# A change to a kernel

A Trainium2 kernel in raw Bass. Each change is traced through the code before it is run; then its result is given, and at the end why.

## The inputs

From the reference program:

~~~python
D_MODEL = 1024
BATCH = 1
SEQ = 512
DEPTH = 1
PLE_DIM = 256
EPS = 1e-6
GLA_HEADS = 4
GLA_DK = D_MODEL // 2 // GLA_HEADS
GLA_DV = D_MODEL // GLA_HEADS
GLA_RANK = 16
GLA_TAU = 16.0
GLA_CHUNK = 64
GLA_QK_W = GLA_HEADS * GLA_DK
GLA_V_W = GLA_HEADS * GLA_DV
ATT_GROUPS = ((128, 1), (512, 4), (2048, 16))
ATT_HEADS_PER_GROUP = 4
ATT_HEAD_DIM = 128
N_ATT_GROUPS = len(ATT_GROUPS)
N_ATT_HEADS = N_ATT_GROUPS * ATT_HEADS_PER_GROUP
ATT_W = ATT_HEADS_PER_GROUP * ATT_HEAD_DIM
ATT_BLOCK = 128
REL_BUCKETS = 32
REL_MAX_DIST = 2048
D_FF = 4 * D_MODEL
NEG_INF = -1e30
SPLIT_SIZES = (GLA_QK_W, GLA_QK_W, GLA_V_W, GLA_V_W, GLA_RANK,
               N_ATT_GROUPS * 3 * ATT_W, 2 * D_MODEL)
IN_COLS = sum(SPLIT_SIZES)
DEPTH_2 = 2
CHUNK = 64
A_HEADS = 4
A_WIDTH = D_MODEL
A_HEAD_DIM = A_WIDTH // A_HEADS
CONV_WIDTH = 4
B_HEADS = 8
B_WIDTH = D_MODEL
B_HEAD_DIM = B_WIDTH // B_HEADS
SB_BLOCK = 128
POOL_WINDOWS = (2, 4, 8, 16)
C_GROUPS = len(POOL_WINDOWS)
def setup_inputs(seed=0):
    out = dict(first_inputs(seed))
    for name, value in second_inputs(seed + 1).items():
        if name != "x":
            out[name + "_2"] = value
    return out
def setup_inputs(seed=0):
    import zlib
    import numpy as np
    out = dict(_drawn_inputs(seed))
    spreads = {}
    factors = {'ln1': 2.82,
     'b_a': 2.754,
     'gla_gn': 5.937,
     'ln3': 200.0,
     'post_norm_g_2': 2.889,
     'bias_i_2': 64.0,
     'head_norm_g_2': 4.201,
     'ln2': 7.067,
     'p': 3.075,
     'w_pp': 3.098,
     'w_pg': 4.45}
    for name, (base, spread) in spreads.items():
        noise = np.random.default_rng([zlib.crc32(name.encode()), seed]).standard_normal(out[name].shape)
        drawn = base * np.exp(spread * noise) if base else spread * noise
        out[name] = __import__('jax').numpy.asarray(drawn.astype(out[name].dtype))
    for name, factor in factors.items():
        out[name] = (out[name] * factor).astype(out[name].dtype)
    return out
~~~

## The kernel

This version passes the check below. Parts that the changes do not touch are left out, as marked.

~~~python
from contextlib import ExitStack
import numpy as np
import concourse.bass as bass
from concourse import mybir
F32 = mybir.dt.float32
F32R = mybir.dt.float32r
U32 = mybir.dt.uint32
ACT = mybir.ActivationFunctionType
ALU = mybir.AluOpType
AX = mybir.AxisListType.X
P = 128
SEQ = 512
MT = SEQ // P
D = 1024
KD = D // P
NCOL = 512
# ... lines 17 to 21 left out
ATT_HEADS, HD = 4, 128
# ... lines 23 to 27 left out
SB_HEADS = 8
# ... lines 29 to 33 left out
KEYS = (2 * P, P, P)
# ... lines 35 to 37 left out
    half = REL_BUCKETS // 2
# ... lines 39 to 62 left out
    def slab(name, w, col, row=0, rows=D, banks=MT):
        slabs.append(Slab(name, [w[row + k * P:row + (k + 1) * P, col:col + NCOL] for k in range(rows // P)], banks))
# ... lines 65 to 117 left out
    for half in range(2):
# ... lines 119 to 144 left out
        s.at, s.first, s.bank0, s.used0, s.end = at, first, bank0, used0, bank0 + s.banks
# ... lines 146 to 154 left out
def two_blocks(nc, W, out):
    slabs = plan_slabs(W)
    by_name = {}
# ... lines 158 to 162 left out
    with ctx:
        def sb(name, shape, dt=F32):
            return ctx.enter_context(nc.sbuf_tensor(name, shape, dt))
        def sem(name):
            return ctx.enter_context(nc.semaphore(name))
# ... lines 168 to 192 left out
        scale = sb("scale", [P, MT])
        even_r = sb("even_r", [P, MT])
# ... lines 195 to 206 left out
        work = ctx.enter_context(nc.psum_tensor("work", [P, 4, 512], F32))
        def view(at, *shape):
            n = int(np.prod(shape))
            assert at + n <= ARENA, (at, shape)
            v = arena[:, at:at + n]
            names = "abc"[:len(shape)]
            if len(shape) == 1:
                return v
            return v.rearrange(f"p ({' '.join(names)}) -> p {' '.join(names)}", **{c: k for c, k in zip(names, shape)})
# ... lines 216 to 221 left out
        sb_r_row = nc.alloc_sbuf_tensor_at("sb_r_row", [P, SEQ], F32, offset=sel_at)
# ... lines 223 to 261 left out
        LO_END = LO_AT + LSTM_HEADS
        parts = {name: nc.alloc_sbuf_tensor_at(f"parts_{name}", [LO_END, SEQ], F32R, offset=arena_at + 4 * at)
                 for name, at in (("neg_e", 21528), ("inter", 22040))}
        if_rows = view(16400 + 8 * SEQ, SEQ)[0:2 * LSTM_HEADS, :]
# ... lines 266 to 274 stand in the diff
        PADDED = POOL_PAD + SEQ
        pool_raw, pool_sum, pooled = view(8192, 4, PADDED), view(10304, 2, PADDED), view(12800, 4, SEQ)
        diag_dram = [nc.dram_tensor(f"bias_diag{g}", (4, P * DIAG[g]), F32, kind="Internal") for g in range(3)]
        LN3, GN, HN, BA, PS, CONV_AT = 0, 8, 16, 24, 28, 44
# ... lines 279 to 283 left out
        proj_full, proj_free = sem("proj_full"), sem("proj_free")
        act_hi_ready, act_ready = sem("act_hi_ready"), sem("act_ready")
# ... lines 286 to 321 left out
        conv_tap, conv_done, conv_silu = sem("conv_tap"), sem("conv_done"), sem("conv_silu")
        qk_full, neg_e_full, inter_full, lstm_kt_full = sem("qk_full"), sem("neg_e_full"), sem("inter_full"), sem("lstm_kt_full")
        w_masked, w_ready, s_ready, q_inter = sem("w_masked"), sem("w_ready"), sem("s_ready"), sem("q_inter")
        lstm_kt_ready, lstm_upd_full, lstm_c_ready = sem("lstm_kt_ready"), sem("lstm_upd_full"), sem("lstm_c_ready")
# ... lines 326 to 331 stand in the diff
        out_full, out_squared = sem("out_full"), sem("out_squared")
        stored = sem("stored")
        def counted(fills):
            at, out_ = 0, {}
            for name, n in fills:
                out_[name] = at
                at += n
            return out_
# ... lines 340 to 347 stand in the diff
        def tile(m):
            return slice(m, m + 1)
        SUMS2_AT = {"pre0": 0, "pre1": 1}
        XN_AT = counted([("ln1", 8), ("ln2", 8), ("pre0", 8), ("pre1", 8)])
        def normed_count(name, m, b):
            return XN_AT[name] + (MT * b + m if name == "pre0" else 2 * m + b) + 1
        def end(name, which=-1):
            return by_name[name][which].end
# ... lines 356 to 361 left out
        def wait_used(eng, block):
# ... lines 363 to 365 left out
            elif s.banks and j == s.n - 1:
                eng.wait_ge(proj_full, s.end)
            else:
                eng.wait_ge(block_used, s.used0 + j + 1)
        SB_UNITS = SB_HEADS * MT
        SB_STEPS = SB_UNITS + 2
        def spread(group, n):
# ... lines 373 to 378 stand in the diff
        gla_rest_blocks = [(s, j) for s in (r0, r1) for j in range(s.n)][2:]
        gla_beside = [gla_rest_blocks[2 * n:2 * n + 2] for n in range(NCH - 1)] + [[]]
        probs_beside = spread(by_name["mix_gate"][:2], 3 * ATT_HEADS)
# ... lines 382 to 389 left out
        def _(sp):
# ... lines 391 to 408 left out
            loads = [(rows1[LN3:LN3 + 8, :], W["ln3"].rearrange("a (k p) -> (a k) p", p=P)),
# ... lines 410 to 455 left out
        def _(pool):
# ... lines 457 to 484 left out
            with pool.Fori(0, n_blocks // RING) as turn:
                for slot in range(RING):
                    pool.wait_ge(hi_ready, turn * RING + (slot + 1))
# ... lines 488 to 492 left out
        def _(act):
# ... lines 494 to 514 left out
            def bank(s, c):
                act.wait_ge(proj_full, s.bank0 + c + 1)
                return proj[:, s.phys(c), :]
            def fill_hi(pair, base, n, turn=None, gain=None, src=None, ready=None, after=0, k0=0, beside=None):
                if after:
                    act.wait_ge(proj_full, after)
                sem_, tile = (act_hi_ready, tile_of(pair)) if pair == "act" else (aux_hi_ready, tile_of(pair))
                for k in range(k0, n):
                    hi, _ = tile(k)
                    if turn is not None:
                        act.wait_ge(turned, turn + k + 1)
                        if gain is None:
                            act.copy(hi, work[:, k % 4, :]).then_inc(sem_, 1)
                        else:
                            act.activation(hi, work[:, k % 4, :], ACT.Copy, scale=cols[:, gain + k:gain + k + 1])\
                               .then_inc(sem_, 1)
                    else:
                        act.wait_ge(ready[0], ready[1](k))
                        act.copy(hi, src[:, k, :]).then_inc(sem_, 1)
                    if beside and k >= 3:
                        prepare(beside.first + beside.n + k - 2)
# ... lines 536 to 548 left out
            def half_squared(src, half, ready):
                for m in range(MT):
                    act.wait_ge(ready[0], ready[1] + m + 1)
# ... lines 552 to 564 left out
            def root_of_rest(own, col, part):
                return act.activation(root[:, own:own + 1], stat[:, col:col + 1], ACT.Sqrt, bias=root[:, part:part + 1],
                                      scale=1.0 / D)
# ... lines 568 to 573 left out
            def own_root(src, s, m):
                act.wait_ge(proj_free, s.bank0 + m + 1)
# ... lines 576 to 584 left out
            def token_hi(name, m, s=None):
                if s is not None:
                    act.wait_ge(proj_full, s.bank0 + m + 1)
                for b in range(2):
                    act.wait_ge(turned, TURN_AT[name] + 2 * m + b + 1)
# ... lines 590 to 597 left out
            act.dma_start(ln1_row[0:1, :], W["ln1"]).then_inc(ln1_row_loaded, 16)
# ... lines 599 to 615 left out
            def values_copied(i, s, m):
                act.copy(gla_v[:, m, i * NCOL:(i + 1) * NCOL], bank(s, m)).then_inc(proj_free, 1)
# ... lines 618 to 633 left out
            for pair in range(2):
                heads = slice(2 * pair, 2 * pair + 2)
                act.wait_ge(gate_done, pair + 1)
                act.activation(q_dec[:, heads, :], gla_b[:, heads, :], ACT.Exp, scale=1.0 / GLA_TAU).then_inc(gla_exp, 1)
            prepare(k0.first + 5)
            act.activation(k_in, gla_b, ACT.Exp, scale=-1.0 / GLA_TAU).then_inc(gla_exp, 1)
            act.activation(decay[:, :].rearrange("p (h c) -> p h c", h=4),
                           gla_b.rearrange("p h (c t) -> p h c t", t=CHUNK)[:, :, :, CHUNK - 1],
                           ACT.Exp, scale=1.0 / GLA_TAU).then_inc(gla_exp, 1)
            act.wait_ge(gla_rest, 1)
            act.activation(k_out, gate_l1, ACT.Exp, scale=1.0 / GLA_TAU).then_inc(gla_exp, 1)
# ... lines 645 to 662 left out
            for m in range(MT):
# ... lines 664 to 667 left out
                for s, j in gla_beside[2 * m] + gla_beside[2 * m + 1]:
                    if j == s.n - 1:
                        i = by_name["gla_r"].index(s)
                        for t in range(MT):
                            act.activation(gla_silu[:, t, i * NCOL:(i + 1) * NCOL], bank(s, t), ACT.Silu).then_inc(proj_free, 1)
# ... lines 673 to 701 left out
            def values(g):
                s = by_name[f"att_v{g}"][0]
                ahead(s)
                for m in range(MT):
                    act.copy(att_v[g][:, m, :], bank(s, m)).then_inc(proj_free, 1)
# ... lines 707 to 711 left out
            def mix_gate_out(s, i):
                for c in range(4):
                    act.activation(mix[:, 4 * i + c, :], bank(s, c), ACT.Sigmoid).then_inc(proj_free, 1)
# ... lines 715 to 743 left out
            act.dma_start(ln2_row, bass.AP(W["ln2"].tensor, 0, [[0, P], [1, D]])).then_inc(ln2_row_loaded, 16)
# ... lines 745 to 809 left out
            half_squared(x, 1, (proj_free, downs[-1].bank0)).then_inc(sums_ready, 1)
# ... lines 811 to 813 left out
            for i, s in enumerate(by_name["ple_p"]):
                for m in range(MT):
                    act.copy(ple_pp[:, m, i * NCOL:(i + 1) * NCOL], bank(s, m)).then_inc(proj_free, 1)
# ... lines 817 to 819 left out
            def embedding_gate(s, m, n):
                if n >= 4:
                    act.wait_ge(ple_done, n - 3)
                act.activation(ple_sig[:, n % 4, :], bank(s, m), ACT.Sigmoid, scale=rstd[:, m:m + 1]).then_inc(proj_free, 1)
# ... lines 824 to 861 left out
            def first_tap(n):
                for c in range(4):
                    at, i = n // 2, n % 2
                    act.wait_ge(proj_free, conv_slabs[n].bank0 + c + 1)
                    tap = CONV_AT + (CONV - 1) * 16 + 8 * at + 4 * i + c
                    act.activation((lstm_q, lstm_k)[at][:, 4 * i + c, :], conv_raw[:, c, :], ACT.Copy,
                                   scale=cols[:, tap:tap + 1]).then_inc(conv_tap, 1)
# ... lines 869 to 878 left out
            def convolved(n):
                for c in range(4):
                    act.wait_ge(conv_done, 4 * n + c + 1)
                    t = (lstm_q, lstm_k)[n // 2][:, 4 * (n % 2) + c, :]
                    act.activation(t, t, ACT.Silu).then_inc(conv_silu, 1)
            k0, k1 = by_name["lstm_k"]
# ... lines 885 to 893 left out
            act.activation(row["emt"], row["emt"], ACT.Exp, scale=-1.0).then_inc(lstm_exps, 1)
# ... lines 895 to 908 left out
            for h in range(LSTM_HEADS):
# ... lines 910 to 919 left out
                for s, j in heads_beside[h + 1]:
                    if j == s.n - 1:
                        i = by_name["lstm_v"].index(s)
                        for m in range(MT):
                            act.activation(v4[:, m, 2 * i:2 * i + 2, 0:LSTM_HD],
                                           bank(s, m).rearrange("p (h c) -> p h c", h=2), ACT.Copy,
                                           scale=even_r[:, m:m + 1]).then_inc(proj_free, 1)
            n = 0
            act.preload_act_table_set("sigmoid_and_others")
            for s in by_name["lstm_o"]:
                ahead(s)
                for m in range(MT):
                    if n >= 2:
                        act.wait_ge(lstm_gated, n - 1)
                    act.activation(gate_tmp[:, n % 2, :], bank(s, m), ACT.Sigmoid, scale=even_r[:, m:m + 1]).then_inc(proj_free, 1)
# ... lines 935 to 939 left out
            for s in by_name["lstm_z"]:
                ahead(s)
                for m in range(MT):
                    if n >= 2:
                        act.wait_ge(ya_ready, n - 1)
                    act.activation(gate_tmp[:, n % 2, :], bank(s, m), ACT.Silu, scale=even_r[:, m:m + 1]).then_inc(proj_free, 1)
                    n += 1
            ahead(by_name["sb_q"][0])
            fill_hi("aux", AUX_AT["ya"], KD, turn=TURN_AT["ya"], gain=HN, beside=by_name["sb_k"][0])
            ahead(by_name["sb_k"][0])
            ahead(by_name["sb_v"][0])
            def log_terms(u):
# ... lines 952 to 958 left out
                step(act.activation(l_, l_, ACT.Exp, scale=-1.0))
# ... lines 960 to 964 left out
            def weights_copied(u):
                nk = (u % MT + 1) * P
                act.wait_ge(sb_at_full, u + 1)
                if u >= 2:
                    act.wait_ge(sb_o_full, u - 1)
                act.copy(sb_at[:, u % 2, 0:nk], work[:, 2, 0:nk]).then_inc(sb_at_ready, 1)
            def sb_values_copied(half):
                s = by_name["sb_v"][half]
# ... lines 973 to 985 stand in the diff
                gated_ahead = 1 <= i <= SB_UNITS and any(s.name == "sb_z" and j == s.n - 1 for s, j in beside[i - 1])
                if gated_ahead:
                    weights(i - 1)
                if 2 <= i < SB_STEPS:
                    weights_copied(i - 2)
                if i < SB_UNITS:
                    log_terms(i)
                if 1 <= i <= SB_UNITS and not gated_ahead:
                    weights(i - 1)
                for s, j in [x_ for later in beside[i:i + 3] for x_ in later]:
                    prepare(s.first + j + 1)
                for s, j in beside[i]:
                    if j == s.n - 1 and s is by_name["sb_v"][1]:
# ... lines 999 to 1012 stand in the diff
            next_root(0)
            own_root(y, s, 1)
            token_hi("pre1", 0, s)
            next_root(1)
            prepare(z0.first + 2)
            token_hi("pre1", 1, s)
# ... lines 1019 to 1024 left out
            token_hi("pre1", 2, s)
            token_hi("pre1", 3, s)
            prepare(z0.first + KD)
            act.preload_act_table_set("silu_and_others")
            for i, s in enumerate(by_name["odd_z"]):
                ahead(s)
                for c in range(4):
                    act.activation(odd_z[:, 4 * i + c, :], bank(s, c), ACT.Silu).then_inc(proj_free, 1)
# ... lines 1033 to 1035 left out
            for g, s in enumerate(by_name["pool_in"]):
                ahead(s)
                for c in range(4):
                    if g:
                        act.wait_ge(pool_done, 4 * (g - 1) + c + 1)
                    act.copy(pool_raw[:, c, POOL_PAD:PADDED], bank(s, c)).then_inc(proj_free, 1)
                if g + 1 == len(POOL_WINDOWS):
                    fill_hi("act", ACT_AT["mixa"], KD, src=odd_z, after=end("pool_in"),
                            ready=(proj_free, lambda k: by_name["pool_mix"][k // 4].bank0 + k % 4 + 1))
# ... lines 1045 to 1049 left out
                for c in range(4):
# ... lines 1051 to 1053 left out
                    elif c == 1:
# ... lines 1055 to 1057 left out
            fill_hi("aux", AUX_AT["mixb"], KD, src=odd_z[:, KD:2 * KD, :], after=end("pool_mix"),
                    ready=(proj_free, lambda k: by_name["pool_mix"][2 + k // 4].bank0 + k % 4 + 1))
# ... lines 1060 to 1068 left out
            step(mean_part(slice(0, MT), slice(2 * MT, 3 * MT)))
            for m in range(MT):
                act.activation(squares[:, MT + m, :], bank(s1, m), ACT.Square, accum_out=stat[:, MT + m:MT + m + 1])\
# ... lines 1072 to 1077 left out
        def _(vec):
            steps = [0]
            def step(ins):
                steps[0] += 1
                ins.then_inc(vec_step, 1)
                vec.wait_ge(vec_step, steps[0])
# ... lines 1084 to 1089 stand in the diff
                    hi, lo = tile_of(pair)(k)
                    vec.wait_ge(hi_sem, base + k + 1)
                    v = work[:, k % 4, :] if turn else src[:, k, :]
                    if gain is None:
                        vec.tensor_tensor(lo, v, hi.bitcast(F32), ALU.subtract).then_inc(sem_, 1)
                    else:
                        vec.scalar_tensor_tensor(lo, v, cols[:, gain + k:gain + k + 1], hi.bitcast(F32),
                                                 ALU.mult, ALU.subtract).then_inc(sem_, 1)
# ... lines 1098 to 1106 left out
            def second_scale(name, which=ALL):
                vec.wait_ge(root2_ready, SUMS2_AT[name] + which.start + 1)
                second = slice(MT + which.start, MT + which.stop)
                step(vec.reciprocal(rstd[:, second], root[:, second]))
            def add_to_x(s, i, m):
                xm = x[:, m, i * NCOL:(i + 1) * NCOL]
                vec.tensor_tensor(xm, xm, bank(s, m), ALU.add).then_inc(proj_free, 1)
            def normed(name, m, src, by, gains):
                for half in range(2):
                    h_ = slice(half * NCOL, (half + 1) * NCOL)
                    vec.scalar_tensor_tensor(normed_x[name][:, m, h_], src[:, m, h_], by, gains[:, h_], ALU.mult, ALU.mult)\
                       .then_inc(x_normed, 1)
            def token_lo(name, m):
                for b in range(2):
                    k, t = slice(4 * b, 4 * b + 4), slice(m * P, (m + 1) * P)
                    vec.wait_ge(act_hi_ready, ACT_AT[name] + 2 * m + b + 1)
                    vec.tensor_tensor(act_lo[:, k, t], work[:, 2 * (m % 2) + b, :].rearrange("p (k t) -> p k t", t=P),
                                      act_hi[:, k, t].bitcast(F32), ALU.subtract).then_inc(act_ready, 1)
            def normed_ln1(m):
                step(token_scale("ln1", tile(m)))
# ... lines 1127 to 1130 left out
                    vec.scalar_tensor_tensor(normed_x["ln1"][:, m, h_], x[:, m, h_], rstd[:, m:m + 1], proj[:, 2 + half, :],
                                             ALU.mult, ALU.mult).then_inc(x_normed, 1)
# ... lines 1133 to 1217 left out
            def gla_gate(i):
                s = by_name["gla_r"][i]
                for m in range(MT):
                    vec.wait_ge(proj_free, s.bank0 + m + 1)
# ... lines 1222 to 1308 left out
            def through_gate(s, first):
                for c in range(4):
                    t = mix[:, first + c, :]
                    vec.tensor_tensor(t, t, bank(s, c), ALU.mult).then_inc(proj_free, 1)
            def mixed(s, first):
                for c in range(4):
                    t, u = mix[:, first + c, :], mix[:, KD + first + c, :]
                    vec.wait_ge(proj_free, s.bank0 + c + 1)
# ... lines 1317 to 1331 left out
                step(token_scale("ln2", tile(m)))
# ... lines 1333 to 1380 left out
            token_scale("ln3").then_inc(gate_scale_ready, 1)
            fill_lo("act", ACT_AT["ln3"], KD, turn=True, gain=LN3, k0=4)
            def embedded(i, m):
                s, n = by_name["ple_gate"][i], i * MT + m
                part = slice(i * NCOL, (i + 1) * NCOL)
                vec.wait_ge(proj_free, s.bank0 + m + 1)
# ... lines 1387 to 1390 left out
                vec.tensor_tensor(normed_x["pre0"][:, m, part], xm, even_row[:, part], ALU.mult).then_inc(x_normed, 1)
# ... lines 1392 to 1415 left out
            vec.scalar_tensor_tensor(scale[:], stat[:, ALL], EPS, scale[:], ALU.mult, ALU.add).then_inc(scale_ready, 1)
# ... lines 1417 to 1427 left out
            def raw_rows(n):
                s = (by_name["lstm_q"] + by_name["lstm_k"])[n]
                for c in range(4):
                    if n:
                        vec.wait_ge(conv_done, 4 * (n - 1) + c + 1)
                    vec.tensor_tensor(conv_raw[:, c, :], bank(s, c), even_r_row, ALU.mult).then_inc(proj_free, 1)
            def convolve(n, c):
                at, i = n // 2, n % 2
                s = (by_name["lstm_q"] + by_name["lstm_k"])[n]
                u, o_ = conv_raw[:, c, :], (lstm_q, lstm_k)[at][:, 4 * i + c, :]
                vec.wait_ge(proj_free, s.bank0 + c + 1)
# ... lines 1439 to 1525 left out
            for m in range(MT):
                for h in range(H):
                    vec.wait_ge(proj_full, core.bank0 + 4 * m + h + 1)
# ... lines 1529 to 1547 left out
            for i, s in enumerate(by_name["lstm_o"]):
                for m in range(MT):
                    vec.wait_ge(proj_free, s.bank0 + m + 1)
# ... lines 1551 to 1555 left out
            for i, s in enumerate(by_name["lstm_z"]):
                for m in range(MT):
                    vec.wait_ge(proj_free, s.bank0 + m + 1)
# ... lines 1559 to 1565 left out
            def queries(half):
                s = by_name["sb_q"][half]
                for h in range(4):
                    vec.scalar_tensor_tensor(sb_q[half][:, h, :], bank(s, h), HD ** -0.5, sb_r_row[:], ALU.mult, ALU.mult)\
                       .then_inc(proj_free, 1)
            def keys(half):
                s = by_name["sb_k"][half]
                for h in range(4):
                    vec.tensor_tensor(sb_k[half][:, h, :], bank(s, h), sb_r_row[:], ALU.mult).then_inc(proj_free, 1)
            def terms(u):
                nk = (u % MT + 1) * P
                z, l_ = work[:, u % 2, 0:nk], sb_l[:, u % 2, 0:nk]
                own = slice(nk - P, nk)
# ... lines 1579 to 1581 left out
                ones = one_col[:, 0:1].to_broadcast([P, nk])
                step(vec.tensor_tensor_scan(l_[:, ::-1], ones, l_[:, ::-1], 0.0, ALU.mult, ALU.add))
                step(vec.tensor_tensor(l_, z, l_, ALU.subtract))
                vec.tensor_tensor(l_[:, own], l_[:, own], before_neg[:], ALU.add).then_inc(sb_t, 1)
# ... lines 1586 to 1602 stand in the diff
            for i in range(SB_STEPS + 1):
                if i >= 3:
# ... lines 1605 to 1610 stand in the diff
                    if s is by_name["sb_q"][1]:
# ... lines 1612 to 1628 stand in the diff
                    vec.wait_ge(proj_free, end(first))
                vec.wait_ge(post_loaded, 32)
                s0, s1 = by_name[second]
                def added(s, i, m):
                    part = slice(i * NCOL, (i + 1) * NCOL)
                    vec.tensor_tensor(y[:, m, part], y[:, m, part], bank(s, m), ALU.add).then_inc(proj_free, 1)
                def summed(s, i, m):
                    part = slice(i * NCOL, (i + 1) * NCOL)
                    vec.wait_ge(proj_free, s.bank0 + m + 1)
                    step(vec.tensor_tensor(y_gain[:, m, part], y[:, m, part],
                                           post_row[0 if name == "post0" else 1][:, part], ALU.mult))
                def into_x(m):
                    step(token_scale(name, tile(m)))
                    for half, done in ((0, x_half), (1, x_final)):
                        h_ = slice(half * NCOL, (half + 1) * NCOL)
                        vec.scalar_tensor_tensor(x[:, m, h_], y_gain[:, m, h_], rstd[:, m:m + 1], x[:, m, h_], ALU.mult, ALU.add)\
                           .then_inc(done, 1)
                def next_normed(m):
                    second_scale("pre1", tile(m))
                    normed("pre1", m, x, rstd[:, MT + m:MT + m + 1], pre1_row)
                if name == "post1":
# ... lines 1650 to 1652 left out
                    for m in range(MT):
                        vec.wait_ge(out_squared, MT + m + 1)
                        step(vec.tensor_tensor(y_gain[:, m, NCOL:D], bank(s1, m), post_row[1][:, NCOL:D], ALU.mult))
# ... lines 1656 to 1695 left out
            for g, s in enumerate(by_name["pool_in"]):
# ... lines 1697 to 1699 left out
                for c in range(4):
                    if g and c == 3 - g:
                        pool_mixed(g - 1)
                    vec.wait_ge(proj_free, s.bank0 + c + 1)
# ... lines 1704 to 1720 left out
        def _(pe):
# ... lines 1722 to 1725 left out
            def natural(m):
                return slice(m * P, (m + 1) * P)
            def by_stride(z):
                return slice(z, SEQ, 4)
            def slab_block(s, j, kind, pair, k, tokens, wait_bank):
                slot = (s.first + j) % RING
                hi, lo = tile_of(pair)(k)
                wh, wl = w_hi[:, slot, :], w_lo[:, slot, :]
                for c in range(4):
                    if j == 0:
                        wait_bank(c)
                    f = slice(c * P, (c + 1) * P)
                    t = tokens(c)
                    a, b = ((hi[:, t], lo[:, t]), (wh, wl)) if kind == "tokens" else ((wh[:, f], wl[:, f]), (hi, lo))
                    ins = three(proj[:, c, :], *a, *b, j == 0, j == s.n - 1)
                    if j == s.n - 1:
                        ins.then_inc(proj_full, 1)
                ins if j == s.n - 1 else ins.then_inc(block_used, 1)
            def slab(s, kind, pair="act", ready=None, tokens=natural, k0=0, before=None):
                for j in range(s.n):
                    if before:
                        before(j)
                    pe.wait_ge(lo_ready, s.first + j + 1)
                    if ready:
                        pe.wait_ge(ready[0], ready[1] + k0 + j + 1)
                    def wait_bank(c):
                        if s.need[c]:
                            pe.wait_ge(proj_free, s.need[c])
                    slab_block(s, j, kind, pair, k0 + j, tokens, wait_bank)
            def slab_by_banks(s, pair, groups, before=None, tokens_ready=None, more=False):
                assert [c for group in groups for c in group] == list(range(s.banks))
                for group in groups:
                    for j in range(s.n):
# ... lines 1759 to 1764 left out
                        for c in group:
                            if j == 0 and s.need[c] and not more:
                                pe.wait_ge(proj_free, s.need[c])
                            if j == 0 and tokens_ready:
                                pe.wait_ge(act_ready, ACT_AT[tokens_ready] + 2 * (c + 1))
# ... lines 1770 to 1777 left out
            def features_by_half(s, name, before):
                for half in range(2):
                    t = slice(half * 2 * P, (half + 1) * 2 * P)
                    for j in range(s.n):
# ... lines 1782 to 1784 left out
                        if j == 0:
                            pe.wait_ge(act_ready, ACT_AT[name] + 4 * (half + 1))
# ... lines 1787 to 1797 left out
            def turn_tokens(name, m):
                for b in range(2):
                    pe.wait_ge(x_normed, normed_count(name, m, b))
                    if m >= 2:
                        pe.wait_ge(act_ready, ACT_AT[name] + 2 * (m - 2) + b + 1)
# ... lines 1803 to 1806 left out
            def slabs_of(name, kind, pair="act", ready=None, skip=0):
# ... lines 1808 to 1810 left out
                if slabs[s0.at - 1].banks % 4:
                    pe.wait_ge(proj_free, s0.bank0)
                if ready:
                    pe.wait_ge(ready[0], ready[1] + KD)
                with pe.Fori(0, len(ss)) as i:
                    for j in range(s0.n):
                        pe.wait_ge(lo_ready, i * s0.n + (s0.first + j + 1))
                        slab_block(s0, j, kind, pair, j, natural,
                                   lambda c: pe.wait_ge(proj_free, i * 4 + (s0.bank0 + c - 3)))
# ... lines 1820 to 1829 left out
            def turn_tile(src, k, ready_sem, base):
                if k >= 4:
                    pe.wait_ge(ready_sem, base + k - 3)
                for m in range(MT):
                    ins = pe.transpose(work[:, k % 4, m * P:(m + 1) * P], src[:, m, k * P:(k + 1) * P], ident[:])
                ins.then_inc(turned, 1)
            def ahead_of(tile):
                def before(k):
                    for t in range(0 if k == 0 else k + 2, min(k + 3, KD)):
                        tile(t)
                return before
            def turn(src, ready_sem, base):
                return ahead_of(lambda k: turn_tile(src, k, ready_sem, base))
            def early_tiles(name, at):
                def before(c, j):
# ... lines 1845 to 1847 left out
            def late_tiles(name, at):
                def before(half, j):
# ... lines 1850 to 1852 left out
            def ready_act(name):
                return act_ready, ACT_AT[name]
# ... lines 1855 to 1890 left out
            for h in range(GLA_HEADS):
                pe.wait_ge(proj_free, by_name["gla_k"][0].bank0 + h + 1)
# ... lines 1893 to 1895 left out
            def gla_r_block(s, j):
                pe.wait_ge(lo_ready, s.first + j + 1)
                slab_block(s, j, "tokens", "act", j, natural, lambda c: pe.wait_ge(proj_free, s.need[c]))
# ... lines 1899 to 1906 left out
            pe.wait_ge(proj_free, end("gla_v"))
# ... lines 1908 to 1937 left out
            for g in range(3):
# ... lines 1939 to 1946 left out
                for h in range(ATT_HEADS):
                    pe.wait_ge(proj_free, sk.bank0 + h + 1)
                    if g == 0 and h >= 2:
                        pe.wait_ge(biased, h - 1)
                    for z in range(4):
                        q_ = att_q[:, h, natural(z)]
                        if g == 0:
                            k0 = max(z - 1, 0) * P
                            n_ = P if z == 0 else 2 * P
                            o_ = work[:, 2 * (h % 2) + z // 2, (z % 2) * 2 * P:(z % 2) * 2 * P + n_]
# ... lines 1957 to 1978 left out
            def probs_turned(u):
                h, g = u // 3, u % 3
                pe.wait_ge(p_scaled, u + 1)
                if g == 0:
                    if h:
                        pe.wait_ge(pt_copied[2], h)
                    for at, (z, kb) in enumerate(pairs):
                        k0 = z * KEYS[0] + (0 if kb < z else P)
# ... lines 1987 to 1995 left out
            def values_weighted(u):
# ... lines 1997 to 2000 left out
                if u == 2:
                    pe.wait_ge(proj_free, end("att_v2"))
# ... lines 2003 to 2009 left out
            for u in range(12):
                if u + 1 < 12:
                    probs_turned(u + 1)
                for s, j in probs_beside[u]:
                    pe.wait_ge(lo_ready, s.first + j + 1)
                    slab_block(s, j, "features", "act", j, natural, lambda c: pe.wait_ge(proj_free, s.need[c]))
# ... lines 2016 to 2021 left out
                    turn_tile(gla_o, t, act_ready, ACT_AT["gla"])
# ... lines 2023 to 2032 left out
            features_by_half(ups[0], "ln2", late_tiles("ln2", [4, 6]))
            slab(ups[1], "features")
            down_pair(0)
            with pe.Fori(0, LOOP_TURNS) as i:
                for at, s in enumerate(LOOP_SLABS):
                    t = at // 3
                    for j in range(s.n):
# ... lines 2040 to 2042 left out
                        slab_block(s, j, "tokens" if at % 3 else "features", f"aux{(1 + t) % 2}" if at % 3 else "act", j,
                                   natural, lambda c: pe.wait_ge(proj_free, i * LOOP_BANKS + s.need[c]))
# ... lines 2045 to 2049 left out
            def turned_x(s, tiles):
                pe.wait_ge(proj_free, s.end)
                for k in tiles:
                    turn_tile(x, k, act_ready, ACT_AT["ln3"])
# ... lines 2054 to 2076 left out
            k0, k1 = by_name["lstm_k"]
            slab(k0, "features")
            pe.wait_ge(lstm_exps, 4)
            pe.wait_ge(act_ready, ACT_AT["pre0"] + KD)
# ... lines 2081 to 2088 left out
            def blocks_beside(todo, kind):
                for s, j in todo:
                    pe.wait_ge(lo_ready, s.first + j + 1)
                    slab_block(s, j, kind, "act", j, natural, lambda c: pe.wait_ge(proj_free, s.need[c]))
# ... lines 2093 to 2145 left out
            slabs_of("lstm_o", "tokens")
            slabs_of("lstm_z", "tokens")
            slab(by_name["sb_q"][0], "features")
            pe.wait_ge(ya_ready, 2 * MT)
            pe.wait_ge(lstm_c_ready, 8 * (MT - 1))
            slab(by_name["sb_k"][0], "features", before=turn(lstm_h, aux_ready, AUX_AT["ya"]))
            slab(by_name["sb_v"][0], "tokens")
            pe.wait_ge(aux_ready, AUX_AT["ya"] + KD)
            def scores(u):
                half, h, nk = u // 16, u % 16 // MT, (u % MT + 1) * P
                if u % 16 == 0:
                    pe.wait_ge(proj_free, by_name["sb_k"][half].end)
                if u >= 2:
                    pe.wait_ge(sb_t, u - 1)
                pe.matmul(work[:, u % 2, 0:nk], sb_q[half][:, h, natural(u % MT)], sb_k[half][:, h, 0:nk],
                          start=True, stop=True).then_inc(sb_z_full, 1)
            def weights_turned(u):
# ... lines 2163 to 2165 left out
                for kb in range(u % MT + 1):
                    ins = pe.transpose(work[:, 2, natural(kb)], sb_l[:, u % 2, natural(kb)], ident[:])
                ins.then_inc(sb_at_full, 1)
            def values(u):
                half, h, n_ = u // 16, u % 16 // MT, u % MT + 1
                if u % 16 == 0:
                    pe.wait_ge(proj_free, by_name["sb_v"][half].end)
                pe.wait_ge(sb_at_ready, u + 1)
# ... lines 2174 to 2202 stand in the diff
            ins_, mixes = by_name["pool_in"], by_name["pool_mix"]
            def mix_group(g):
                slab(mixes[g], "features", pair=f"aux{g % 2}", ready=(aux_ready, AUX_AT["pool"] + 4 * g))
            slab(ins_[0], "features")
            for g in range(1, len(POOL_WINDOWS)):
                slab(ins_[g], "features")
                mix_group(g - 1)
            def out_slab(s, pair, banks, free=None, ready=None, more=False):
                for j in range(s.n):
                    pe.wait_ge(lo_ready, s.first + j + 1)
                    if ready:
                        pe.wait_ge(ready[0], ready[1] + j + 1)
                    slot = (s.first + j) % RING
                    hi, lo = tile_of(pair)(j)
                    for c in range(MT):
                        if free and j == 0:
                            pe.wait_ge(proj_free, free[c])
                        t = natural(c)
# ... lines 2221 to 2227 left out
            out_slab(out0[0], "act", work, ready=ready_act("mixa"))
            mix_group(len(POOL_WINDOWS) - 1)
            out_slab(out0[1], "act", proj, free=out1[1].need)
            out_slab(out1[0], "aux", work, ready=(aux_ready, AUX_AT["mixb"]), more=True)
            slab_by_banks(out1[1], "aux", ONE_BY_ONE, more=True)
_INS = ["x", "p", "ln1", "w_in", "w_a2", "b_a", "gla_gn", "w_o_gla", "w_o_attn", "w_out", "ln2", "w_mlp1", "w_mlp2",
# ... lines 2234 to 2256 left out
~~~

## The check

Each version is built for the chip and then run in the instruction-level simulator with its race detector on. The run must end, and the outputs must be finite and agree with the reference within bounds. A version can fail by a data race, a semaphore race, a deadlock, NaN or inf, wrong values, a read of memory that it has not written, or a refusal by the build. The simulator fills memory that was never written with NaN and refuses most reads of bytes that still belong to an earlier tile. The race detector takes semaphore waits and drains, with what follows from them, as order. Queue order serves between TensorE's matmuls and transposes, except in the row-tile case below; on another engine it does not order a compute instruction's write after an earlier compute instruction's read, whatever the distance. It also counts as data races, when nothing orders them, two engines on one PSUM bank and 32-partition quadrant, reads included; two matmuls from different row tiles of one tiling mode into one bank and quadrant; and two Pool instructions in which different Q7 cores both read or both write the same 16 partitions, the cores being counted from each operand's start partition. A wait on an engine's compute instruction covers its earlier compute instructions. Most reads of SBUF or PSUM bytes last written under another tensor's name are refused, padding included.

## Change 1, to the kernel above

~~~diff
--- before.py
+++ after.py
@@ -266,9 +266,9 @@
         lstm_reset = view(21008, SEQ)
         lstm_h, gate_tmp = view(4096, MT, D), view(17408, 2, SEQ)
         sb_q, sb_k = [view(8192, 4, SEQ), view(4096, 4, SEQ)], [view(10240, 4, SEQ), view(6144, 4, SEQ)]
-        sb_v, sb_o = [view(12288, MT, SEQ), view(14336, MT, SEQ)], view(0, MT, D)
+        sb_v, sb_o = [view(12288, MT, SEQ), view(14336, MT, SEQ)], view(0, SB_HEADS, SEQ)
         sb_l, sb_at = view(16384, 2, SEQ), view(17408, 2, SEQ)
-        sb_gate = view(12288, MT, SEQ)
+        sb_gate = view(12288, 4, SEQ)
         y, y_gain = view(8192, MT, D), view(0, MT, D)
         post_row = [view(16384, D), view(17408, D)]
         odd_z = view(0, 16, SEQ)
@@ -326,6 +326,7 @@
         lstm_gated, ya_ready = sem("lstm_gated"), sem("ya_ready")
         sb_z_full, sb_abs, sb_l1, sb_t, sb_a = sem("sb_z_full"), sem("sb_abs"), sem("sb_l1"), sem("sb_t"), sem("sb_a")
         sb_at_full, sb_at_ready, sb_o_full, sb_o_copied = sem("sb_at_full"), sem("sb_at_ready"), sem("sb_o_full"), sem("sb_o_copied")
+        sb_z_scaled, sb_gate_ready = sem("sb_z_scaled"), sem("sb_gate_ready")
         yb_ready, post_loaded = sem("yb_ready"), sem("post_loaded")
         pre1_loaded = sem("pre1_loaded")
         pool_done = sem("pool_done")
@@ -340,8 +341,7 @@
         ACT_AT = counted([("ln1", 8), ("gla", 8), ("mix", 8), ("ln2", 8), ("ln3", 8), ("pre0", 8), ("yb", 8),
                           ("pre1", 8), ("mixa", 8)])
         AUX_AT = counted([("att", 4), ("mlp", 4 * (D_FF // NCOL)), ("p", 2), ("ya", 8), ("pool", 16), ("mixb", 8)])
-        TURN_AT = counted([("ln1", 8), ("gla", 8), ("ln2", 8), ("p", 2), ("ln3", 8), ("pre0", 8), ("ya", 8), ("yb", 8),
-                           ("pre1", 8)])
+        TURN_AT = counted([("ln1", 8), ("gla", 8), ("ln2", 8), ("p", 2), ("ln3", 8), ("pre0", 8), ("ya", 8), ("pre1", 8)])
         SUMS_AT = counted([("ln3", 1), ("ln_f", 1)])
         ROOT_AT = counted([("ln1", MT), ("ln2", MT), ("ln3", 1), ("ln_f", 1), ("post0", MT), ("post1", MT)])
         ALL = slice(0, MT)
@@ -373,6 +373,7 @@
             todo = [(s, j) for s in group for j in range(s.n)]
             return [todo[len(todo) * i // n:len(todo) * (i + 1) // n] for i in range(n)]
         beside = spread(slabs[by_name["sb_q"][1].at:by_name["even_out0"][1].at + 1], SB_STEPS + 1)
+        z_end = [i for i in range(SB_STEPS + 1) for s, j in beside[i] if s.name == "sb_z" and j == s.n - 1]
         heads_beside = spread(by_name["lstm_v"], LSTM_HEADS + 1)
         r0, r1 = by_name["gla_r"]
         gla_front = [(r0, 0), (r0, 1)]
@@ -973,13 +974,12 @@
                 for m in range(MT):
                     act.activation(sb_v[half][:, m, :], bank(s, m), ACT.Copy, scale=even_r[:, m:m + 1]).then_inc(proj_free, 1)
             def gates(i):
-                s = by_name["sb_z"][i]
-                act.wait_ge(sb_o_full, SB_UNITS // 2)
-                for m in range(MT):
-                    if i:
-                        act.wait_ge(yb_ready, m + 1)
-                    act.activation(sb_gate[:, m, :], bank(s, m), ACT.Silu, scale=even_r[:, m:m + 1]).then_inc(proj_free, 1)
+                for c in range(4):
+                    act.wait_ge(sb_z_scaled, 4 * i + c + 1)
+                    act.activation(sb_gate[:, c, :], sb_gate[:, c, :], ACT.Silu).then_inc(sb_gate_ready, 1)
                 act.preload_act_table_set("natural_log_exp_and_others")
+            def yb_hi(k0, n):
+                fill_hi("act", ACT_AT["yb"], n, src=sb_o, ready=(yb_ready, lambda k: k + 1), after=end("sb_z"), k0=k0)
             sb_values_copied(0)
             act.preload_act_table_set("natural_log_exp_and_others")
             for i in range(SB_STEPS + 1):
@@ -999,14 +999,15 @@
                         sb_values_copied(1)
                     elif j == s.n - 1 and s.name == "sb_z":
                         gates(by_name["sb_z"].index(s))
+                if i > z_end[1]:
+                    k = i - z_end[1] - 1
+                    yb_hi(k, k + 1)
             ahead(by_name["even_out0"][1])
-            fill_hi("act", ACT_AT["yb"], 2, turn=TURN_AT["yb"], after=end("sb_z"))
-            act.wait_ge(yb_ready, 2 * MT)
+            yb_hi(SB_STEPS - z_end[1], KD)
             for r in range(2):
                 act.dma_start(post_row[r], bass.AP(W["post_norm_g_2"].tensor, r * D, [[0, P], [1, D]]))\
                    .then_inc(post_loaded, 16)
             act.dma_start(pre1_row, bass.AP(W["pre_norm_g_2"].tensor, D, [[0, P], [1, D]])).then_inc(pre1_loaded, 16)
-            fill_hi("act", ACT_AT["yb"], KD, turn=TURN_AT["yb"], k0=2, beside=by_name["even_out1"][0])
             halves_squared(y, by_name["even_out1"])
             s, z0 = by_name["even_out1"][1], by_name["odd_z"][0]
             own_root(y, s, 0)
@@ -1084,6 +1085,8 @@
             def bank(s, c):
                 vec.wait_ge(proj_full, s.bank0 + c + 1)
                 return proj[:, s.phys(c), :]
+            def natural(m):
+                return slice(m * P, (m + 1) * P)
             def fill_lo(pair, base, n, turn=False, gain=None, src=None, k0=0):
                 hi_sem, sem_ = (act_hi_ready, act_ready) if pair == "act" else (aux_hi_ready, aux_ready)
                 for k in range(k0, n):
@@ -1586,17 +1589,25 @@
             def output(u):
                 h, blk = u // MT, u % MT
                 vec.wait_ge(sb_o_full, u + 1)
-                vec.tensor_copy(sb_o[:, blk, h * HD:(h + 1) * HD], work[:, 3, 0:HD]).then_inc(sb_o_copied, 1)
-            def gated(i):
-                vec.wait_ge(sb_o_copied, SB_UNITS // 2 * (i + 1))
-                for m in range(MT):
-                    vec.wait_ge(proj_free, by_name["sb_z"][i].bank0 + m + 1)
-                    o_ = sb_o[:, m, i * NCOL:(i + 1) * NCOL]
-                    vec.tensor_tensor(o_, o_, sb_gate[:, m, :], ALU.mult).then_inc(yb_ready, 1)
+                vec.tensor_copy(sb_o[:, h, natural(blk)], work[:, 3, 0:P]).then_inc(sb_o_copied, 1)
+            def gates_scaled(i):
+                s = by_name["sb_z"][i]
+                vec.wait_ge(sb_o_full, SB_UNITS // 2)
+                for c in range(4):
+                    if i:
+                        vec.wait_ge(yb_ready, c + 1)
+                    vec.tensor_tensor(sb_gate[:, c, :], bank(s, c), sb_r_row[:], ALU.mult)\
+                       .then_inc(sb_z_scaled, 1)
+            def gated(h):
+                vec.wait_ge(sb_o_copied, MT * (h + 1))
+                vec.wait_ge(sb_gate_ready, h + 1)
+                vec.tensor_tensor(sb_o[:, h, :], sb_o[:, h, :], sb_gate[:, h % 4, :], ALU.mult).then_inc(yb_ready, 1)
             def first_half_out(name, i):
                 s = by_name[name][i]
                 for m in range(MT):
                     vec.tensor_copy(y[:, m, i * NCOL:(i + 1) * NCOL], bank(s, m)).then_inc(proj_free, 1)
+            GATED_AT = {z_end[0] + 1: (0, 1), z_end[0] + 2: (2, 3), z_end[1] + 1: (4, 5), z_end[1] + 2: (6,)}
+            assert all(MT * (max(hs) + 1) <= i - 2 for i, hs in GATED_AT.items())
             queries(0)
             fill_lo("aux", AUX_AT["ya"], KD, turn=True, gain=HN)
             keys(0)
@@ -1605,6 +1616,11 @@
                     output(i - 3)
                 if i < SB_UNITS:
                     terms(i)
+                for h in GATED_AT.get(i, ()):
+                    gated(h)
+                if i > z_end[1]:
+                    k = i - z_end[1] - 1
+                    fill_lo("act", ACT_AT["yb"], k + 1, src=sb_o, k0=k)
                 for s, j in beside[i]:
                     if j < s.n - 1:
                         continue
@@ -1612,17 +1628,16 @@
                         queries(1)
                     elif s is by_name["sb_k"][1]:
                         keys(1)
-                    elif s is by_name["sb_z"][0]:
-                        gated(0)
+                    elif s.name == "sb_z":
+                        gates_scaled(by_name["sb_z"].index(s))
                     elif s is by_name["even_out0"][0]:
                         first_half_out("even_out0", 0)
-            gated(1)
-            fill_lo("act", ACT_AT["yb"], 2, turn=True)
+            gated(7)
+            fill_lo("act", ACT_AT["yb"], 7, src=sb_o, k0=SB_STEPS - z_end[1])
             first_half_out("even_out0", 1)
+            fill_lo("act", ACT_AT["yb"], KD, src=sb_o, k0=7)
             def layer_out(name, first, second):
-                if name == "post0":
-                    fill_lo("act", ACT_AT["yb"], KD, turn=True, k0=2)
-                else:
+                if name == "post1":
                     pool_mixed(3)
                     fill_lo("aux", AUX_AT["mixb"], KD, src=odd_z[:, KD:2 * KD, :])
                 if name == "post0":
@@ -2174,29 +2189,22 @@
                 if u:
                     pe.wait_ge(sb_o_copied, u)
                 for kb in range(n_):
-                    ins = pe.matmul(work[:, 3, 0:HD], sb_at[:, u % 2, natural(kb)], sb_v[half][:, kb, h * HD:(h + 1) * HD],
+                    ins = pe.matmul(work[:, 3, 0:P], sb_v[half][:, kb, h * HD:(h + 1) * HD], sb_at[:, u % 2, natural(kb)],
                                     start=(kb == 0), stop=(kb == n_ - 1))
                 ins.then_inc(sb_o_full, 1)
             for i in range(SB_STEPS + 1):
                 if i < SB_UNITS:
                     scores(i)
-                if i == SB_STEPS:
-                    pe.wait_ge(yb_ready, MT)
-                    pe.wait_ge(sb_o_copied, SB_UNITS - 1)
-                    for k in range(2):
-                        turn_tile(sb_o, k, act_ready, ACT_AT["yb"])
                 for s, j in beside[i]:
                     pe.wait_ge(lo_ready, s.first + j + 1)
-                    slab_block(s, j, "features" if s.name in ("sb_q", "sb_k") else "tokens",
+                    slab_block(s, j, "features" if s.name in ("sb_q", "sb_k", "sb_z") else "tokens",
                                "aux" if s.name == "even_out0" else "act", j, natural,
                                lambda c: pe.wait_ge(proj_free, s.need[c]))
                 if 1 <= i <= SB_UNITS:
                     weights_turned(i - 1)
                 if 2 <= i < SB_STEPS:
                     values(i - 2)
-            pe.wait_ge(yb_ready, 2 * MT)
-            slab(by_name["even_out1"][0], "tokens", ready=ready_act("yb"),
-                 before=ahead_of(lambda k: turn_tile(sb_o, k, act_ready, ACT_AT["yb"]) if k >= 2 else None))
+            slab(by_name["even_out1"][0], "tokens", ready=ready_act("yb"))
             slab_by_banks(by_name["even_out1"][1], "act", LAST_TWO, before=early_tiles("pre1", [(2, 2), (2, 6)]))
             features_by_half(by_name["odd_z"][0], "pre1", late_tiles("pre1", [6, 7]))
             slabs_of("odd_z", "features", skip=1)
~~~

### Trace

1. Hunks in diff order, with no judgement.
 - Views: `sb_o` becomes `view(0, SB_HEADS, SEQ)`, 8x512 in place of 4x1024. `sb_gate` becomes 4x512 at 12288. Extents do not change.
 - Semaphores: `sb_z_scaled` and `sb_gate_ready` are added. `TURN_AT` loses "yb". `z_end` is added.
 - ACT `gates`: Silu in place on `sb_gate`. `yb_hi` fills `act_hi` from `sb_o`.
 - ACT loop and tail: `yb_hi` after `z_end[1]`. The turned fills go, and so does the `yb_ready` 2*MT wait before the row DMAs.
 - DVE: `natural`; `output` writes feature-major; `gates_scaled`, `gated(h)`, `GATED_AT` and an assert; `fill_lo` from `sb_o`.
 - PE: `values` swaps its operands, `sb_z` becomes "features", and the turns of `sb_o` go.

2. Shapes. `pe.matmul(work[:, 3, 0:P], sb_v[half][:, kb, h*HD:(h+1)*HD], sb_at[:, u % 2, natural(kb)], ...)`. The product is lhsT.T @ rhs, so 128 head features land on partitions and 128 queries on columns; keys contract, as before. The output is 512 bytes per partition, in one bank. `output(u)` stores it at `sb_o[:, h, natural(blk)]`: u=0 gives head 0 columns 0-127, u=17 gives head 4 columns 128-255, u=31 gives head 7 columns 384-511. All 8x512 words are written. The layout is consistent.

3. Does the gate layout match? With "features", bank c holds 128 features by 512 tokens, so the token scale must run along the row. `sb_r_row[:]` does that, as `queries` and `keys` use it. Slab 0 covers heads 0-3, slab 1 heads 4-7, and `sb_gate[:, h % 4, :]` agrees. One PSUM input and one SBUF input on DVE is legal. The values are right if the steps complete.

4. Positions. The range runs from `sb_q[1]` to `even_out0[1]`. With seven slabs of 8 blocks, 56 blocks spread over 35 trips, trip i starting at 56*i//35. A slab ending at index 31 ends in trip 19, index 39 in trip 24, index 47 in trip 29, index 55 in trip 34. The slab order is in left-out lines. Is the assert met? `GATED_AT` puts heads 4,5 at `z_end[1] + 1` and needs 24 <= z_end[1] - 1; head 6 needs 28 <= z_end[1]. A second gate slab ending in trip 29 satisfies both; one ending in trip 24 would not. The tail `yb_hi(SB_STEPS - z_end[1], KD)` makes sense with 34 - 29 = 5, while 24 would run k to 9 past the eight tiles. The printed code does not fix the order, but its arithmetic fits 29. That value is used below.

5. Does overwriting `sb_gate` race? Its words 12288-14335 are `sb_v[0]`. `gates_scaled` waits `sb_o_full` 16, so units 0-15 have been read. For slab 1, `if i: vec.wait_ge(yb_ready, c + 1)` covers `gated(c)`'s read, and that read came after `sb_gate_ready`, hence after ACT's in-place write. ACT waits `sb_z_scaled` 4i+c+1. The orders close.

6. Does `gated(h)` see a full head? Outputs finished before it in trip i number i-2. Trip 20, heads 0,1: needs 8, has 18. Trip 21, heads 2,3: needs 16, has 19. Trip 30, head 5: needs 24, has 28. Trip 31, head 6: needs 28, has 29. `gated(7)` needs 32, and trip 34 issues `output(31)`. The DVE self-waits on `sb_o_copied` are met.

7. Are the `act_hi` tiles still in use by `sb_z` when `yb_hi` writes them? `fill_hi(..., after=end("sb_z"))` waits for the last gate matmul. `even_out0` uses "aux". `fill_lo` waits `act_hi_ready`, which follows. This source carries no hazard.

8. What did the old block signal that the new one must? The removed ACT line is `act.activation(sb_gate[:, m, :], bank(s, m), ACT.Silu, scale=...).then_inc(proj_free, 1)`: four increments per gate slab, marking each bank as read. The new bank reader is `vec.tensor_tensor(sb_gate[:, c, :], bank(s, c), sb_r_row[:], ALU.mult)` with `.then_inc(sb_z_scaled, 1)`. The new Silu has `.then_inc(sb_gate_ready, 1)`. `gated` increments only `yb_ready`. Could another line raise `proj_free` for these banks? `yb_hi` raises `act_hi_ready`, `fill_lo` raises `act_ready`, `output` raises `sb_o_copied`. None does, and the slab bookkeeping is not altered.

9. Is the count exact enough for this to matter? `queries`, `keys`, `sb_values_copied` and `first_half_out` each give 4 per 4-bank slab, and consumers wait `s.bank0 + m + 1`, so `proj_free` is a running count of banks. Let B be `sb_z[0].bank0`. Before that slab all earlier banks give B. Bank 0 of the slab would have made B+1, up to B+4.

10. Run it. PE in trip 19 finishes `sb_z[0]`, and `proj_full` reaches B+4. DVE scales four banks, `sb_z_scaled` becomes 4, and `proj_free` stays B. In trip 20 PE issues `scores(20)` and then the next slab's block j=0. `slab_block` calls `wait_bank(c)`, here `pe.wait_ge(proj_free, s.need[c])`. `s.need` is computed in left-out lines; the looped form of the same rule prints `i * 4 + (s0.bank0 + c - 3)`, which for bank0 = B+4 and c=0 gives B+1. The count is B.

11. Can later releases supply the missing one? The remaining ones are `first_half_out` on `even_out0`, which needs those slabs' `proj_full`, and everything after it. All of it stands behind PE's stalled wait in PE's own program order. Then `weights_turned(19)` never issues, ACT stops in `weights_copied(19)`, and DVE stops in `output(19)`. The slab order does not help: any slab following a gate slab needs its banks freed.

12. Forecast. The layout, gate reuse and fills close. The bank release for both `sb_z` slabs is lost on every schedule, so PE should wait for ever on `proj_free` B+1 around trip 20. The left-out slab order leaves a small chance that the assert stops the build first.

Verdict before the run: it deadlocks (chance of passing: 2 in 100).

### Result

The version deadlocked.

~~~text
DeadlockException: Deadlock detected!
simulate(): machine quiescent with 36 timeline(s) still parked — deadlock:
  core 0 I-1142: parked on SemWait { wait: SyncWait { sync_type: semaphore, id: 115, ant_name: Some("lo_ready"), wait_mode: sem_ge_imm, wait_value: Some(485), wait_reg: None }, receive_overhead_ns: 0 }
  core 0 I-14111: parked on SemWait { wait: SyncWait { sync_type: semaphore, id: 118, ant_name: Some("proj_free"), wait_mode: sem_ge_imm, wait_value: Some(293), wait_reg: None }, receive_overhead_ns: 29 }
  core 0 I-1502: parked on SemWait { wait: SyncWait { sync_type: semaphore, id: 114, ant_name: Some("hi_ready"), wait_mode: sem_ge_reg, wait_value: None, wait_reg: Some("Pool_tmp_1499") }, receive_overhead_ns: 35 }
  core 0 I-3996: parked on SemWait { wait: SyncWait { sync_type: s
~~~

## Trying a fix

Steps 8 to 10 found it: the wait `proj_free` 293 at I-14111 fits B+1 with B likely 292, the release that `gates_scaled` dropped. I-1142's 485 is `lo_ready`; the message is cut. The bank's reader must release it; waiting on `proj_free` also orders the Silu, making `sb_z_scaled` redundant.

~~~diff
--- before.py
+++ after.py
@@ -327,5 +327,5 @@
         sb_z_full, sb_abs, sb_l1, sb_t, sb_a = sem("sb_z_full"), sem("sb_abs"), sem("sb_l1"), sem("sb_t"), sem("sb_a")
         sb_at_full, sb_at_ready, sb_o_full, sb_o_copied = sem("sb_at_full"), sem("sb_at_ready"), sem("sb_o_full"), sem("sb_o_copied")
-        sb_z_scaled, sb_gate_ready = sem("sb_z_scaled"), sem("sb_gate_ready")
+        sb_gate_ready = sem("sb_gate_ready")
         yb_ready, post_loaded = sem("yb_ready"), sem("post_loaded")
         pre1_loaded = sem("pre1_loaded")
@@ -976,5 +976,5 @@
             def gates(i):
                 for c in range(4):
-                    act.wait_ge(sb_z_scaled, 4 * i + c + 1)
+                    act.wait_ge(proj_free, by_name["sb_z"][i].bank0 + c + 1)
                     act.activation(sb_gate[:, c, :], sb_gate[:, c, :], ACT.Silu).then_inc(sb_gate_ready, 1)
                 act.preload_act_table_set("natural_log_exp_and_others")
@@ -1598,5 +1598,5 @@
                         vec.wait_ge(yb_ready, c + 1)
                     vec.tensor_tensor(sb_gate[:, c, :], bank(s, c), sb_r_row[:], ALU.mult)\
-                       .then_inc(sb_z_scaled, 1)
+                       .then_inc(proj_free, 1)
             def gated(h):
                 vec.wait_ge(sb_o_copied, MT * (h + 1))
~~~

Each gate slab again gives four releases, one per bank read, so the running count reaches B+4 and later slabs proceed. ACT's wait counts the scaling of its own bank; the next slab's releases follow PE's waits. The chief risk is a hidden fault: the removed `fill_hi` also carried `beside=by_name["even_out1"][0]`, whose `prepare` calls are likely made up by left-out catch-up calls. That risk is small against a plain count repair. Chance of passing: 87 in 100.

The patched version passed the check.

The run confirms that four releases per gate slab end the deadlock, and that the forecast's worry about the removed `beside=` brought no fault here; its catch-up `prepare` calls are a guess at left-out lines. It does not show which slab or trip the 293 belongs to, and the patched version was not run on a chip. The patch cures the fault, gives up no part of the change and leaves no other place to mend.

## Why change 1 failed

The rule comes from the code: `proj_free` is a running count of `proj` banks read, so it must be raised once for each bank that a later wait on it counts, by the bank's reader or by an instruction ordered after that read. The sentence "The bank's reader must release it" in the try is stricter than this: the Silu, which waited for the scaling, could have raised it in the reader's place. Before the change ACT's Silu read the bank and carried that increment itself. A chip would be harmed too, because the engines synchronize only through semaphores and this one never reaches its value.

The trace in hindsight. The forecast was right. Step 8 decided it, by asking which signal the removed ACT line gave; steps 9 to 11 carried it to PE's wait. One detail of step 11 is false on the trace's own trips: DVE stops in `output(18)`, not in `output(19)`. PE issues `values(18)` in trip 20 only after the stalled block, so `sb_o_full` stays at 18, and `output(18)` in DVE's trip 21 waits for 19. This does not change the verdict. Steps 4 and 10 rested on a guess about the left-out slab order ("That value is used below") and on left-out `s.need`; the run got past the build, so the assert in step 4 did not fire. The pass of the patched version bears out steps 2, 3, 5, 6 and 7 in the simulator: layout, gate layout, gate reuse, full heads and fills.

To carry over. When a change moves the read of a PSUM bank from one engine to another, check that the running release count that the next matmul into the banks waits for is still raised, by the new reader or by an instruction ordered after its read, and that the new read does not raise only a private semaphore with no such release behind it.
